# A change to a kernel

A Trainium2 kernel in Tile for eight cores. Each change is traced through the code before it is run; then its result is given, and at the end why.

## The inputs

From the reference program:

~~~python
D_MODEL = 1024
BATCH = 1
SEQ = 512
DEPTH = 1
MIX_WIDTH = D_MODEL
CONV_WIDTH = MIX_WIDTH // 2
CONV_GROUPS = 8
CONV_K = 3
MLSTM_HEADS = 4
MLSTM_V_DIM = (MIX_WIDTH - CONV_WIDTH) // MLSTM_HEADS
MLSTM_QK_DIM = MLSTM_V_DIM // 2
CHUNK = 128
D_FF = 2816
FFN_RESIDUAL_SCALE = 0.5
EPS = 1e-6
NEG_INF = -1e30
IN_SIZES = (CONV_WIDTH, CONV_WIDTH, CONV_WIDTH,
            MLSTM_HEADS * MLSTM_QK_DIM, MLSTM_HEADS * MLSTM_QK_DIM,
            MLSTM_HEADS * MLSTM_V_DIM, MLSTM_HEADS * MLSTM_V_DIM,
            2 * MLSTM_HEADS, 2 * MLSTM_HEADS)
W_IN_COLS = sum(IN_SIZES)
kernel_name = "hybrid_conv_mlstm_macaron_sandwich_encoder"
_drawn_inputs = setup_float32
def setup_float32(seed: int = 0) -> dict:
    key = jax.random.key(0)
    ks = jax.random.split(key, 20)
    H = MLSTM_HEADS
    def nrm(k, shape, scale):
        return jax.random.normal(k, shape, jnp.float32) * scale
    def gain(k, n):
        return 1.0 + 0.05 * jax.random.normal(k, (DEPTH, n), jnp.float32)
    f_bias = jnp.tile(jnp.linspace(3.0, 6.0, H, dtype=jnp.float32), 2)[None, :] + nrm(ks[12], (DEPTH, 2 * H), 0.1)
    return {
        'x': jax.random.normal(ks[0], (BATCH, SEQ, D_MODEL), jnp.float32),
        'norm_ffn1_pre': gain(ks[1], D_MODEL),
        'norm_ffn1_post': gain(ks[2], D_MODEL),
        'w_ffn1_in': nrm(ks[3], (DEPTH, D_MODEL, 2 * D_FF), D_MODEL ** -0.5),
        'w_ffn1_out': nrm(ks[4], (DEPTH, D_FF, D_MODEL), D_FF ** -0.5),
        'norm_mix_pre': gain(ks[5], D_MODEL),
        'norm_mix_post': gain(ks[6], D_MODEL),
        'w_mix_in': nrm(ks[7], (DEPTH, D_MODEL, W_IN_COLS), D_MODEL ** -0.5),
        'conv_w': nrm(ks[8], (DEPTH, CONV_K, CONV_WIDTH), CONV_K ** -0.5),
        'conv_b': nrm(ks[9], (DEPTH, CONV_WIDTH), 0.02),
        'gate_i_bias': nrm(ks[10], (DEPTH, 2 * H), 0.1),
        'gate_f_bias': f_bias,
        'mlstm_norm': gain(ks[11], H * MLSTM_V_DIM),
        'w_mix_out': nrm(ks[13], (DEPTH, MIX_WIDTH, D_MODEL), MIX_WIDTH ** -0.5),
        'norm_ffn2_pre': gain(ks[14], D_MODEL),
        'norm_ffn2_post': gain(ks[15], D_MODEL),
        'w_ffn2_in': nrm(ks[16], (DEPTH, D_MODEL, 2 * D_FF), D_MODEL ** -0.5),
        'w_ffn2_out': nrm(ks[17], (DEPTH, D_FF, D_MODEL), D_FF ** -0.5),
    }
def setup_float32(seed=0):
    import zlib
    import numpy as np
    out = dict(_drawn_inputs(seed))
    spreads = {}
    factors = {'conv_b': 4.499, 'gate_i_bias': 8.0, 'mlstm_norm': 3.206, 'norm_ffn2_post': 3.637}
    for name, (base, spread) in spreads.items():
        noise = np.random.default_rng([zlib.crc32(name.encode()), seed]).standard_normal(out[name].shape)
        drawn = base * np.exp(spread * noise) if base else spread * noise
        out[name] = __import__('jax').numpy.asarray(drawn.astype(out[name].dtype))
    for name, factor in factors.items():
        out[name] = (out[name] * factor).astype(out[name].dtype)
    return out
def setup_inputs():
    return {k: jnp.asarray(v).astype(jnp.bfloat16) for k, v in setup_float32(0).items()}
~~~

## The kernel

This version passes the check below. Parts that the changes do not touch are left out, as marked.

~~~python
from contextlib import contextmanager
import concourse.bass as bass
from concourse import mybir
from concourse.masks import make_identity
BF = mybir.dt.bfloat16
F32 = mybir.dt.float32
I32 = mybir.dt.int32
ALU = mybir.AluOpType
ACT = mybir.ActivationFunctionType
ET = mybir.EngineType
AX = mybir.AxisListType
G8 = [list(range(8))]
EPS = 1e-6
D = 1024
FF = 352
MS = [128, 128, 96]
LNSET = "natural_log_exp_and_others"
SILUSET = "silu_and_others"
DOUBLE = {
    "hT", "sg", "gs", "ur", "pnsq", "pnl", "pnr", "pn_z", "pn_xg", "pn_zg", "rsq", "ur_c", "bg_c", "prsq", "prl", "prr", "pr_g", "pr_xn0", "pr_xn1", "E", "den", "hx", "hh", "hs", "hj",
    "hl", "hr", "yt", "xb", "xf0", "xf1", "cgs", "eo_", "fn_xs", "fn_l", "fn_ss", "fn_r",
}
def input_shard_spec():
    r = ("core_a", "core_b", "hbm")
    return {"w_ffn1_out": (None, r, None), "w_ffn2_out": (None, r, None)}
PARTS = [[(0, 4), (4, 4)], [(0, 4), (4, 2), (6, 2)]]
class K:
    def __init__(self, tc, ins, outs):
        self.tc, self.nc, self.ins, self.out = tc, tc.nc, ins, outs[0]
    def pt(self, tag, shape, dtype=F32):
        return self.psum.tile(shape, dtype, name=f"ps_{tag}", tag=tag, bufs=6 if tag == "big" else 2)
    def wt(self, name, shape, dtype=F32):
        return self.work.tile(shape, dtype, name=name, tag=name, bufs=2 if name in DOUBLE else 1)
    def ct(self, name, shape, dtype=F32):
        return self.const.tile(shape, dtype, name=name)
    def warm(self, n, tag="big", cols=512):
        for _ in range(n):
            p = self.pt(tag, [128, cols])
            self.nc.tensor.matmul(p[:], lhsT=self.onesb[:], rhs=self.wz[:, 0:cols], start=True, stop=True)
    def load_ffn_in(self, name, tile, ks):
        w = self.ins[name]
        for k in ks:
            for gu in range(2):
                src = w[0, 256 * k : 256 * (k + 1), bass.ds(self.pid * FF + gu * 2816, FF)]
                self.nc.sync.dma_start(out=tile[:, 2 * k : 2 * k + 2, gu, :], in_=src.rearrange("(k p) f -> p k f", p=128))
    def load_ffn_out(self, name, tile):
        nc, w = self.nc, self.ins[name]
        nc.sync.dma_start(out=tile[:, 0:2, :], in_=w[0, 0:256, :].rearrange("(k p) f -> p k f", p=128))
        nc.sync.dma_start(out=tile[0:96, 2, :], in_=w[0, 256:352, :])
    def ldx(self, c, hfs):
        for hf in hfs:
            r = 384 - 128 * c if hf else 128 * c
            self.nc.sync.dma_start(out=self.xt[c][hf][:], in_=self.ins["x"][0, r : r + 128, :])
    def load_x(self):
        self.xt = [[self.ct(f"xt{c}{hf}", [128, D], BF) for hf in range(2)] for c in range(2)]
        self.vg = self.ct("vg", [8, 128], BF)
        self.nc.scalar.dma_start(out=self.vg[:], in_=self.ins["norm_ffn1_pre"][0, :].rearrange("(f p) -> f p", p=128))
        self.ldx(0, (0, 1))
    def loads(self):
# ... lines 60 to 72 left out
        nc.gpsimd.memset(vr[:], 0.0)
        rows = ["norm_ffn1_post", "norm_mix_pre", "norm_mix_post", "norm_ffn2_pre", "norm_ffn2_post"]
        for i, n in enumerate(rows):
            nc.gpsimd.dma_start(out=vr[8 * i : 8 * i + 8, :], in_=ins[n][0, :].rearrange("(f p) -> f p", p=128))
        nc.gpsimd.dma_start(out=vr[40:43, :], in_=ins["conv_w"][0, :, bass.ds(self.pidp // 2 * 128, 128)])
# ... lines 78 to 85 left out
        wm = ins["w_mix_in"]
        def cols(dst, col, n):
            nc.sync.dma_start(out=dst, in_=wm[0, :, bass.ds(col, n)].rearrange("(k p) f -> p k f", p=128))
        self.wall = self.ct("wall", [128, 8, 260], BF)
        self.wo = self.ct("wo", [128, 8, 128], BF)
# ... lines 91 to 99 left out
    def loads_late(self):
        nc, h = self.nc, self.h
        nc.vector.memset(self.wo[:, :, 0:1], 0.0)
        nc.vector.memset(self.wmo[:, :, 0:1], 0.0)
        wm = self.ins["w_mix_in"]
        for dst, col in ((self.wo[:], h * 128 + 2560),):
            nc.sync.dma_start(out=dst, in_=wm[0, :, bass.ds(col, 128)].rearrange("(k p) f -> p k f", p=128))
        for j in range(2):
            nc.sync.dma_start(out=self.wmo[:, j, :], in_=self.ins["w_mix_out"][0, bass.ds(h * 128 + 512 * j, 128), :])
    def loads2(self):
        nc = self.nc
        nc.vector.memset(self.w1i[:, :, :, 0:1], 0.0)
        nc.vector.memset(self.w1o[:, :, 0:1], 0.0)
        self.load_ffn_in("w_ffn2_in", self.w1i, range(4))
        self.load_ffn_out("w_ffn2_out", self.w1o)
    def consts(self):
        nc = self.nc
        self.ones = self.ct("ones", [128, 128], F32)
        nc.vector.memset(self.ones[:], 1.0)
        self.onesb = self.ct("onesb", [128, 128], BF)
        nc.vector.memset(self.onesb[:], 1.0)
        self.wz = self.ct("wz", [128, 512], BF)
        nc.vector.memset(self.wz[:], 0.0)
        self.eps = self.ct("eps", [128, 1], F32)
        nc.vector.memset(self.eps[:], EPS)
        self.ident = self.ct("ident", [128, 128], F32)
        self.rev = self.ct("rev", [128, 128], F32)
        for t, pat, base, cm in ((self.ident, 1, 0, -1), (self.rev, 1, -127, 1)):
            nc.gpsimd.affine_select(
                out=t[:], in_=self.ones[:], pattern=[[pat, 128]], compare_op=ALU.is_equal, fill=0.0, base=base, channel_multiplier=cm
            )
        self.identb = self.ct("identb", [128, 128], BF)
        nc.vector.tensor_copy(self.identb[:], self.ident[:])
        self.revb = self.ct("revb", [128, 128], BF)
        nc.vector.tensor_copy(self.revb[:], self.rev[:])
    def setup_small(self):
        nc = self.nc
        self.pidv = nc.vector.partition_id()
        self.half = nc.tensor.partition_id() % 2
        pv = self.pt("small", [128, 64], BF)
        nc.tensor.transpose(pv[:], self.vr[:], self.identb[0:64, 0:64])
        self.vec = self.ct("vec", [128, 64], F32)
        nc.vector.tensor_copy(self.vec[:], pv[:])
        nc.vector.tensor_scalar(self.vec[:, 0:8], self.vec[:, 0:8], 0.5, None, ALU.mult)
        nc.vector.tensor_scalar(self.vec[:, 32:40], self.vec[:, 32:40], 0.5, None, ALU.mult)
        self.vec2 = self.ct("vec2", [128, 8], F32)
        nc.vector.tensor_tensor(self.vec2[:], self.vec[:, 16:24], self.vec[:, 24:32], ALU.mult)
        po = self.pt("small", [128, 8, 64], BF)
        for f in range(8):
            nc.tensor.transpose(po[:, f, :], self.xo[:, 128 * f : 128 * f + 128], self.identb[0:64, 0:64])
        self.xT = [self.ct(f"xT0_{c}", [128, 8, 32], F32) for c in range(2)]
        for c in range(2):
            nc.vector.tensor_copy(self.xT[c][:, :, 0:16], po[:, :, 32 * c : 32 * c + 16])
            nc.vector.tensor_copy(self.xT[c][:, :, 16:32], po[:, :, 32 * c + 16 : 32 * c + 32][:, :, ::-1])
    def setup_mixer(self):
        nc = self.nc
        g = nc.gpsimd
        def sel(dst, src, pat, base, cm):
            g.affine_select(out=dst, in_=src, pattern=[[pat, 128]], compare_op=ALU.is_ge, fill=0.0, base=base, channel_multiplier=cm)
        neg1 = self.ct("neg1", [128, 128], BF)
        g.memset(neg1[:], -1.0)
        self.tri = {}
        for n, st, b in (("U", 1, 0), ("L", -1, 0), ("S", -1, -1)):
            self.tri[n] = self.ct("tri" + n, [128, 128], BF)
            sel(self.tri[n][:], self.onesb[:], st, b, -st)
        self.rowm = {}
        for n, src, st, b, cm in (("X", neg1, 1, 0, -1), ("O", self.onesb, -1, -1, 1), ("Y", neg1, 1, -127, 1)):
            t = self.rowm[n] = self.ct("rowm" + n, [128, 2, 128], BF)
            k = 1 if n == "O" else 0
            sel(t[:, k, :], src[:], st, b, cm)
            g.memset(t[:, 1 - k, :], 1.0 if n == "O" else -1.0)
        self.m32 = self.ct("m32", [128, 32], F32)
        m = self.ct("m32_", [128, 32], F32)
        g.tensor_tensor(m[:], self.ident[:, 0:32], self.ident[:, 32:64], ALU.add)
        g.tensor_tensor(m[:], m[:], self.ident[:, 64:96], ALU.add)
        g.tensor_tensor(m[:], m[:], self.ident[:, 96:128], ALU.add)
        g.tensor_copy(self.m32[:, 0:16], m[:, 0:16])
        g.tensor_copy(self.m32[:, 16:32], m[:, 16:32][:, ::-1])
        self.neg = self.ct("neg", [128, 256], F32)
        g.memset(self.neg[:], -3e38)
        self.e0 = self.ct("e0", [128, 1], F32)
        g.memset(self.e0[:], 0.0)
        g.memset(self.e0[0:1, :], 1.0)
        self.lf = self.ct("g_lf", [128, 3, 3], F32)
        g.memset(self.lf[:], 0.0)
        self.u = self.ct("u", [128, 258], BF)
        g.memset(self.u[:, 0:1], 0.0)
        self.v1 = self.ct("v1", [128, 4, 130], BF)
        g.memset(self.v1[:, :, 128:130], 1.0)
    def setup_mixer2(self):
        nc = self.nc
        h, half = self.pidv // 2, self.pidv % 2
        xsel = [half * 4 + h, (1 - half) * 4 + h]
        self.gb = self.ct("gb", [128, 4], F32)
        for j in range(4):
            c = xsel[j % 2] + 8 * (j // 2)
            nc.vector.tensor_copy(self.wall[:, :, 256 + j : 257 + j], self.wg[:, :, bass.ds(c, 1)])
            nc.vector.tensor_copy(self.gb[:, j : j + 1], self.gball[:, bass.ds(c, 1)])
        self.cw = self.ct("cw", [128, 3], F32)
        nc.vector.tensor_copy(self.cw[:, 0:1], self.vec[:, bass.ds(half * 2 + 40, 1)])
        nc.vector.tensor_copy(self.cw[:, 1:2], self.vec[:, 41:42])
        nc.vector.tensor_copy(self.cw[:, 2:3], self.vec[:, bass.ds(42 - half * 2, 1)])
        self.dg = self.ct("dg", [128, 3, 128], BF)
        for i in range(3):
            nc.gpsimd.tensor_scalar(self.dg[:, i, :], self.identb[:], self.cw[:, i : i + 1], None, ALU.mult)
    def rsqrt_act(self, ss, name, n, shape):
        nc = self.nc
        l = self.wt(name + "l", shape)
        nc.scalar.activation(l[:], ss, ACT.Ln, bias=self.eps[:], scale=1.0 / n)
        r = self.wt(name + "r", shape)
        nc.scalar.activation(r[:], l[:], ACT.Exp, scale=-0.5)
        return r
    def g1(self):
        nc = self.nc
        pg = self.pt("small", [128, 8], BF)
        nc.tensor.transpose(pg[:], self.vg[:], self.identb[0:8, 0:8])
        self.g1c = self.ct("g1c", [128, 8], F32)
        nc.vector.tensor_copy(self.g1c[:], pg[:])
    def transposed(self, c, hfs, plan):
# ... lines 219 to 221 left out
        for hf in hfs:
            idm = self.revb if hf else self.identb
            for f0, n, eng in plan[hf]:
                pt = self.pt("big" if c == 0 else "small", [128, n, 128], BF)
                for f in range(n):
                    nc.tensor.transpose(pt[:, f, :], self.xt[c][hf][:, 128 * (f0 + f) : 128 * (f0 + f) + 128], idm[:])
                parts.append((hf, f0, n, pt, eng))
        for hf, f0, n, pt, eng in parts:
            if eng == "v":
                nc.vector.tensor_tensor(
                    x0n[:, f0 : f0 + n, 128 * hf : 128 * hf + 128],
                    pt[:],
                    self.g1c[:, f0 : f0 + n].unsqueeze(2).broadcast_to([128, n, 128]),
                    ALU.mult,
                )
            else:
                for f in range(n):
                    nc.scalar.activation(
                        x0n[:, f0 + f, 128 * hf : 128 * hf + 128], pt[:, f, :], ACT.Copy, scale=self.g1c[:, f0 + f : f0 + f + 1]
                    )
    def scale_rows(self, c, rs):
        nc = self.nc
        hl = self.wt(f"rs_h{c}", [128, 2, 2], BF)
        nc.vector.tensor_copy(hl[:, 0, :], rs[:])
        nc.vector.tensor_tensor(hl[:, 1, :], rs[:], hl[:, 0, :], ALU.subtract)
        yield
        pr = self.pt("small", [128, 256])
        for hf in range(2):
            for i in range(2):
                nc.tensor.matmul(
                    pr[:, 128 * hf : 128 * hf + 128],
                    lhsT=hl[:, i, hf : hf + 1].broadcast_to([128, 128]),
                    rhs=(self.revb if hf else self.identb)[:],
                    start=i == 0,
                    stop=i == 1,
                )
        yield
        nc.vector.tensor_copy(self.rb[c][:], pr[:])
        yield
    def sums(self, c):
        nc = self.nc
        ss = self.wt("fn_ss", [128, 2])
        j = [self.wt(f"fn_j{hf}", [128, D], BF) for hf in range(2)]
        x0, x1 = self.xt[c]
        nc.vector.tensor_tensor_reduce(
            out=j[1][:], in0=x1[:], in1=x1[:], scale=1.0, scalar=0.0, op0=ALU.mult, op1=ALU.add, accum_out=ss[:, 1:2]
        )
        nc.scalar.activation(j[0][:], x0[:], ACT.Square, accum_out=ss[:, 0:1])
        return self.rsqrt_act(ss[:], "fn_", D, [128, 2])
    def glu(self, j, pg, pu, hT, rb):
        nc = self.nc
        m = MS[j]
        sg = self.wt("sg", [128, 256], F32)
        if rb is None:
            nc.scalar.activation(sg[0:m, :], pg[0:m, :], ACT.Silu)
            nc.vector.tensor_tensor(hT[0:m, j, :], pu[0:m, :], sg[0:m, :], ALU.mult)
        else:
            gs = self.wt("gs", [128, 256], F32)
            ur = self.wt("ur", [128, 256], F32)
            nc.vector.tensor_tensor(gs[0:m, :], pg[0:m, :], rb[0:m], ALU.mult)
            nc.scalar.activation(sg[0:m, :], gs[0:m, :], ACT.Silu)
            nc.vector.tensor_tensor(ur[0:m, :], pu[0:m, :], rb[0:m], ALU.mult)
            nc.vector.tensor_tensor(hT[0:m, j, :], ur[0:m, :], sg[0:m, :], ALU.mult)
    def ffn(self, c, xn, wi, wo, send, kouter=None, rha=False, evac="vsvs", rb=None):
        nc = self.nc
        hT = self.wt("hT", [128, 3, 256], BF)
        if kouter is not None:
            ps = [[self.pt("big", [128, 256]) for _ in range(2)] for _ in range(3)]
            def mm(j, gu, k):
                m = MS[j]
                nc.tensor.matmul(
                    ps[j][gu][0:m, :], lhsT=wi[:, k, gu, 128 * j : 128 * j + m], rhs=xn(k), start=k == 0, stop=k == 7
                )
            for k in range(6):
                for j in range(3):
                    for gu in range(2):
                        mm(j, gu, k)
                if k % 2 == 1:
                    next(kouter)
            for j in range(3):
                for gu in range(2):
                    for k in (6, 7):
                        mm(j, gu, k)
            for j in range(3):
                self.glu(j, ps[j][0], ps[j][1], hT, rb)
            yield
        else:
            for j in range(3):
                m = MS[j]
                pg = self.pt("big", [128, 256])
                pu = self.pt("big", [128, 256])
# ... lines 313 to 320 left out
                yield
        def put(part, f, n, po, eng):
            f -= PARTS[c][part][0]
            if rha:
                src = po.rearrange("p e (s a) -> p e s a", a=32)
                dst = send[part][:, :, 2 * f : 2 * (f + n), :].rearrange("p s (e h) a -> p e s (h a)", h=2)
            else:
                src = po.rearrange("p e (h s a) -> p (e h) s a", h=2, a=16)
                dst = send[part][:, :, 2 * f : 2 * (f + n), :].rearrange("p s f a -> p f s a")
            if eng == "v":
                nc.vector.tensor_copy(dst, src)
            else:
                nc.scalar.copy(dst, src)
        for f2 in range(4):
            part = [i for i, (f, n) in enumerate(PARTS[c]) if f <= 2 * f2 < f + n][0]
            step = 1 if PARTS[c][part][0] == 6 else 2
            for f in range(2 * f2, 2 * f2 + 2, step):
                po = self.pt("big", [128, step, 256])
                for e in range(step):
                    for j in range(3):
                        m = MS[j]
                        nc.tensor.matmul(
                            po[:, e, :], lhsT=wo[0:m, j, 128 * (f + e) : 128 * (f + e) + 128], rhs=hT[0:m, j, :], start=j == 0, stop=j == 2
                        )
                put(part, f, step, po[:], evac[f2] if step == 2 else "vs"[f % 2])
            yield
    @contextmanager
    def exchanges(self, dsts):
        with self.tc.collective(replica_groups=G8, shared_outs=dsts, sems=len(dsts)) as cc:
            self.cc, self.sems = cc, list(cc.sems)
            yield
    def exchange(self, parts, **pattern):
        for d, s in parts:
            sem = self.sems.pop(0)
            n = self.cc.remote_dma_broadcast_einops(d, s, remote_sem=sem, **pattern)
            self.cc.wait_inc(sem, n, acquire=[d])
    def a2a(self, recv, send, g=slice(None)):
        self.exchange(
            [(r[:], s[:].rearrange("p s f a -> p s (f a)")) for r, s in zip(recv[g], send[g])], rearrange="R P S F -> S P R F"
        )
    def reduce8(self, c, recv):
        y = self.pt("small", [128, 8, 32])
        for (f, n), part in zip(PARTS[c], recv):
            for r in range(8):
                self.nc.tensor.matmul(
                    y[:, f : f + n, :],
                    lhsT=self.identb[:],
                    rhs=part[:, r, :].rearrange("p (f a) -> p f a", a=32),
                    start=r == 0,
                    stop=r == 7,
                )
        return y
    def reduce4(self, c, recv):
        y = self.pt("small", [128, 8, 32])
        for g in range(2):
            for hf in range(2):
                for i in range(4):
                    self.nc.tensor.matmul(
                        y[:, 4 * g : 4 * g + 4, 16 * hf : 16 * hf + 16],
                        lhsT=self.identb[:],
                        rhs=recv[g][:, 2 * i + hf, :].rearrange("p (f a) -> p f a", a=16),
                        start=i == 0,
                        stop=i == 3,
                    )
        return y
    def vecb(self, i):
        return self.vec[:, 8 * i : 8 * i + 8].unsqueeze(2).broadcast_to([128, 8, 32])
    def featsum(self, sq):
        ss = self.pt("small", [128, 32])
        for f in range(8):
            self.nc.tensor.matmul(ss[:], lhsT=self.onesb[:], rhs=sq[:, f, :], start=f == 0, stop=f == 7)
        return ss
    def chain_rows(self, c, reduce, recv, gpost, gpre, dst, rows):
        nc = self.nc
        xT = self.xT[c]
        fused = gpost != 0
        if fused:
            xg = self.wt("pn_xg", [128, 8, 32])
            nc.vector.tensor_tensor(xg[:], xT[:], self.vecb(gpre), ALU.mult)
        y = reduce(c, recv)
        sq = self.wt("pnsq", [128, 8, 32], BF)
        nc.scalar.activation(sq[:], y[:], ACT.Square)
        z = self.wt("pn_z", [128, 8, 32])
        if fused:
            zg = self.wt("pn_zg", [128, 8, 32])
            nc.vector.tensor_tensor(zg[:], y[:], self.vec2[:].unsqueeze(2).broadcast_to([128, 8, 32]), ALU.mult)
        nc.vector.tensor_tensor(z[:], y[:], self.vecb(gpost), ALU.mult)
        yield
        ss = self.featsum(sq)
        r = self.rsqrt_act(ss[:], "pn", D, [128, 32])
        xn = [self.wt(f"pr_xn{g}", [128, 4, 32], BF) for g in range(2)]
        x1 = self.xT[c] = self.ct(f"x1_{c}_{gpost}", [128, 8, 32])
        def make_x1():
            nc.vector.tensor_tensor(z[:], z[:], r[:].unsqueeze(1).broadcast_to([128, 8, 32]), ALU.mult)
            nc.vector.tensor_tensor(x1[:], z[:], xT[:], ALU.add)
        if not fused:
            make_x1()
        for g in range(2):
            fs = slice(4 * g, 4 * g + 4)
            if fused:
                nc.vector.tensor_tensor(zg[:, fs, :], zg[:, fs, :], r[:].unsqueeze(1).broadcast_to([128, 4, 32]), ALU.mult)
                nc.vector.tensor_tensor(xn[g][:], zg[:, fs, :], xg[:, fs, :], ALU.add)
            else:
                gv = self.vec[:, 8 * gpre + 4 * g : 8 * gpre + 4 * g + 4].unsqueeze(2).broadcast_to([128, 4, 32])
                nc.vector.tensor_tensor(xn[g][:], x1[:, fs, :], gv, ALU.mult)
        if fused:
            make_x1()
        for g in range(2):
            if fused:
                self.exchange([(dst[g], xn[g][:].rearrange("p f a -> p (f a)"))], repeat="R P F -> S P R F")
            else:
                self.exchange([(dst[g], xn[g][:].rearrange("p f (h a) -> p (f h) a", a=16))], repeat="R P F a -> S P F (R a)")
            yield
        sq = self.wt("prsq", [128, 8, 32], BF)
        nc.scalar.activation(sq[:], x1[:], ACT.Square)
        yield
        ss = self.featsum(sq)
        r = self.rsqrt_act(ss[:], "pr", D, [128, 32])
        self.exchange([(rows[:], r[:])], repeat="R P F -> S P R F")
        yield
    def chain(self, c, reduce, recv, gpost, gpre, rsqrt, dst, last=False):
        nc = self.nc
        y = reduce(c, recv)
        sq = self.wt("pnsq", [128, 8, 32], BF)
        nc.scalar.activation(sq[:], y[:], ACT.Square)
        z = self.wt("pn_z", [128, 8, 32])
        nc.vector.tensor_tensor(z[:], y[:], self.vecb(gpost), ALU.mult)
        yield
        ss = self.featsum(sq)
        r = rsqrt(ss[:], "pn", D, [128, 32])
        rb = r[:].unsqueeze(1).broadcast_to([128, 8, 32])
        nc.vector.tensor_tensor(z[:], z[:], rb, ALU.mult)
        if last:
            xb = self.wt("xb", [128, 8, 32], BF)
            nc.vector.tensor_tensor(xb[:, :, 0:16], z[:, :, 0:16], self.xT[c][:, :, 0:16], ALU.add)
            nc.vector.tensor_tensor(xb[:, :, 16:32][:, :, ::-1], z[:, :, 16:32], self.xT[c][:, :, 16:32], ALU.add)
            yield
            pf = self.pt("small", [32, 8, 128], BF)
# ... lines 459 to 461 left out
            nc.vector.tensor_copy(xf[0][:], pf[:, 0:4, :].rearrange("p f c -> p (f c)"))
            nc.scalar.copy(xf[1][:], pf[:, 4:8, :].rearrange("p f c -> p (f c)"))
            out = self.out
            self.exchange([(dst[g][:], xf[g][:]) for g in range(2)], repeat="R P F -> S P R F")
            for g in range(2):
                o = out[0, 128 * c : 128 * c + 128, 512 * g : 512 * g + 512].rearrange("(r a) d -> a r d", a=16)
                nc.sync.dma_start(out=o, in_=dst[g][0:16, :, :])
                o = out[0, 384 - 128 * c : 512 - 128 * c, 512 * g : 512 * g + 512].rearrange("(r a) d -> a r d", a=16)
                nc.sync.dma_start(out=o[:, ::-1, :], in_=dst[g][16:32, :, :])
            yield
            return
        x1 = self.ct(f"x1_{c}_{gpost}", [128, 8, 32])
        nc.vector.tensor_tensor(x1[:], z[:], self.xT[c][:], ALU.add)
        self.xT[c] = x1
        yield
        sq = self.wt("prsq", [128, 8, 32], BF)
        nc.scalar.activation(sq[:], x1[:], ACT.Square)
        xg = self.wt("pr_g", [128, 8, 32])
        nc.vector.tensor_tensor(xg[:], x1[:], self.vecb(gpre), ALU.mult)
        yield
        ss = self.featsum(sq)
        r = rsqrt(ss[:], "pr", D, [128, 32])
        xn = [self.wt(f"pr_xn{g}", [128, 4, 32], BF) for g in range(2)]
        for g in range(2):
# ... lines 486 to 488 left out
        yield
        self.exchange([(dst[g], xn[g][:].rearrange("p f a -> p (f a)")) for g in range(2)], repeat="R P F -> S P R F")
        yield
    def last(self, c, recv, gpost, dst):
        nc = self.nc
        x = self.pt("small", [128, 256], BF)
# ... lines 495 to 499 left out
        self.warm(3)
        for (f, n), part in zip(PARTS[c], recv):
            for r in range(8):
                nc.tensor.matmul(
                    y[:, f : f + n, :], lhsT=self.identb[:], rhs=part[:, r, :].rearrange("p (f a) -> p f a", a=32), start=r == 0, stop=r == 7
                )
        sq = self.wt("pnsq", [128, 8, 32], BF)
        nc.scalar.activation(sq[:], y[:], ACT.Square)
        yg = self.wt("la_y", [128, 8, 32], BF)
        gv = self.vecb(gpost)
        nc.vector.tensor_tensor(yg[:, :, 0:16], y[:, :, 0:16], gv[:, :, 0:16], ALU.mult)
        nc.vector.tensor_tensor(yg[:, :, 16:32][:, :, ::-1], y[:, :, 16:32], gv[:, :, 16:32], ALU.mult)
        self.warm(1)
        ss = self.featsum(sq)
        sc = self.wt("la_s", [128, 1])
        j = self.wt("la_j", [128, 32])
        nc.vector.tensor_tensor_reduce(out=j[:], in0=ss[:], in1=self.m32[:], scale=1.0, scalar=0.0, op0=ALU.mult, op1=ALU.add, accum_out=sc[:])
        r = self.rsqrt_act(sc[:], "la", D, [128, 1])
        t = self.pt("small", [128, 256], BF)
        for f in range(8):
            nc.tensor.transpose(t[32 * (f // 2) : 32 * (f // 2) + 32, 128 * (f % 2) : 128 * (f % 2) + 128], yg[:, f, :], self.identb[:])
        xf = self.wt("la_o", [128, 256], BF)
        nc.vector.scalar_tensor_tensor(xf[:], t[:], r[:], xt[:], ALU.mult, ALU.add)
        self.exchange([(dst[q][:], xf[32 * q : 32 * q + 32, :]) for q in range(4)], repeat="R P F -> S P R F")
        for q in range(4):
            cs = slice(256 * q, 256 * q + 256)
            o = self.out[0, 128 * c : 128 * c + 128, cs].rearrange("(r a) d -> a r d", a=16)
            nc.sync.dma_start(out=o, in_=dst[q][0:16, :, :])
            o = self.out[0, 384 - 128 * c : 512 - 128 * c, cs].rearrange("(r a) d -> a r d", a=16)
            nc.scalar.dma_start(out=o[:, ::-1, :], in_=dst[q][16:32, :, :])
    def own(self, c, k):
        return self.xm[c][k // 4][:, bass.ds(self.half + 2 * (k % 4), 1), :].rearrange("p h t -> p (h t)")
    def oth(self, c, k):
        return self.xm[c][k // 4][:, bass.ds(2 * (k % 4) + 1 - self.half, 1), :].rearrange("p h t -> p (h t)")
    def rows(self, c, half, ps=slice(None)):
        return self.rw[c][ps, :, bass.ds(half * 16, 16)]
    def mx_vkq(self, c):
        nc = self.nc
        po = self.pt("big", [128, 196])
        pv = self.pt("big", [128, 132])
        p = self.pt("big", [128, 128])
        for ks in (range(4), range(4, 8)):
            if ks[0]:
                yield
            for k in ks:
                nc.tensor.matmul(po[:], lhsT=self.oth(c, k), rhs=self.wall[:, k, 64:260], start=k == 0, stop=k == 7)
            for k in ks:
                nc.tensor.matmul(pv[:], lhsT=self.own(c, k), rhs=self.wall[:, k, 128:260], start=k == 0, stop=k == 7)
            for k in ks:
                nc.tensor.matmul(p[:], lhsT=self.wall[:, k, 0:128], rhs=self.own(c, k), start=k == 0, stop=k == 7)
        yield
        half = self.pidv % 2
        s3 = lambda t: t.rearrange("p (r a) -> p r a", a=16)
        rc = self.rc[c] = self.ct(f"rc{c}", [128, 2])
        dj = self.wt("dj", [128, 128])
        for i, hf in enumerate((half, 1 - half)):
            nc.vector.tensor_tensor_reduce(
                out=s3(dj[:]), in0=self.rows(c, hf), in1=s3(self.ident[:]), scale=1.0, scalar=0.0, op0=ALU.mult, op1=ALU.add, accum_out=rc[:, i : i + 1]
            )
        nc.vector.scalar_tensor_tensor(self.Gt[:, 2 + c, :], po[:, 192:196], rc[:, 1:2], self.gb[:], ALU.mult, ALU.add)
        nc.vector.scalar_tensor_tensor(self.Gt[:, c, :], pv[:, 128:132], rc[:, 0:1], self.gb[:], ALU.mult, ALU.add)
        yield
        nc.vector.tensor_tensor(s3(self.kT[:, c, :]), s3(p[64:128, :]), self.rows(c, half, slice(64, 128)), ALU.mult)
        nc.vector.scalar_tensor_tensor(s3(self.qT[:, c, :]), s3(p[0:64, :]), 0.125, self.rows(c, half, slice(0, 64)), ALU.mult, ALU.mult)
        yield
        nc.scalar.activation(self.v1[:, 2 + c, 0:128], po[:, 64:192], ACT.Copy, scale=rc[:, 1:2])
        nc.scalar.activation(self.v1[:, c, 0:128], pv[:, 0:128], ACT.Copy, scale=rc[:, 0:1])
        nc.scalar.activation(self.kO[:, c, :], po[:, 0:64], ACT.Copy, scale=rc[:, 1:2])
        nc.gpsimd.tensor_scalar(self.nrc[:, c : c + 1], rc[:, 0:1], -1.0, None, ALU.mult)
        yield
    def mx_conv_mm(self, c):
        nc = self.nc
        n = 129 if c else 128
        half = self.pidp % 2
        rsq = self.wt("rsq", [128, 129])
        s3 = lambda t: t.rearrange("p (r a) -> p r a", a=16)
        nc.gpsimd.tensor_tensor(s3(rsq[:, 0:128]), self.rows(c, half), self.rows(c, half), ALU.mult)
        if c:
            o = self.rw[c][:, 7, bass.ds(31 - 16 * half, 1)]
            nc.gpsimd.tensor_tensor(rsq[:, 128:129], o, o, ALU.mult)
        pa = self.pt("big", [128, 129])
# ... lines 581 to 605 left out
    def mx_conv_taps(self):
        pcv = self.pt("small", [128, 256])
        for i in range(3):
            self.nc.tensor.matmul(pcv[:], lhsT=self.dg[:, i, :], rhs=self.u[:, i : i + 256], start=i == 0, stop=i == 2)
        def evac(t):
            self.nc.vector.scalar_tensor_tensor(
                self.ycT[:, t, :], pcv[:, 128 * t : 128 * t + 128], self.vec[:, 43:44], self.bgs[:, t, :], ALU.add, ALU.mult
            )
        return evac
# ... lines 615 to 625 left out
        nc.scalar.activation(so, so, ACT.Exp, scale=-1.0)
        yield
    def mixer_alloc(self):
        self.Gt = self.ct("Gt", [128, 4, 4])
        self.rw = [self.ct(f"rw{c}", [128, 8, 32]) for c in range(2)]
        self.rc = [None, None]
        self.nrc = self.ct("nrc", [128, 2])
        self.kO = self.ct("kO", [128, 2, 64])
        self.kT = self.ct("kT", [64, 2, 128], BF)
        self.qT = self.ct("qT", [64, 2, 128], BF)
        self.bgs = self.ct("bgs", [128, 2, 128])
        self.ycT = self.ct("ycT", [128, 2, 128], BF)
        self.so = self.ct("so", [128, 2, 128])
        self.ymT = self.ct("ymT", [128, 2, 128], BF)
    def mixer(self, send):
# ... lines 641 to 670 left out
        def col(t, *ix):
            return t[(slice(None),) + ix].broadcast_to([128, 128])
        def row_i(blocks, d, idm):
            r = self.pt("big", [128, 256])
            for i, b in enumerate(blocks):
                for hl in range(2):
                    nc.tensor.matmul(
                        r[:, 128 * i : 128 * i + 128], lhsT=col(ih, hl, b, slice(d, d + 1)), rhs=idm[:], start=i + hl == 0, stop=False
                    )
            return r
        def row_f(r, n, g, k1, c1, c2):
            m = self.rowm[n]
            for hl in range(2):
                nc.tensor.matmul(
                    r[:, 128 * k1 : 128 * k1 + 128], lhsT=col(lh, hl, g, slice(c1, c1 + 1)), rhs=m[:, 1 if n == "O" else 0, :], start=False, stop=False
                )
            for hl in range(2):
                nc.tensor.matmul(
                    r[:], lhsT=col(lh, hl, g, slice(c2, c2 + 1)), rhs=m[:].rearrange("p k t -> p (k t)"), start=False, stop=hl == 1
                )
# ... lines 691 to 695 left out
        B = self.pt("small", [128, 3, 2])
# ... lines 697 to 710 left out
        SX = self.wt("SX", [128, 2, 128])
        SY = self.wt("SY", [128, 2, 128])
        for dst, st in ((SX, 1), (SY, -1)):
# ... lines 714 to 716 left out
        MX = self.wt("MX", [128, 256])
        MY = self.wt("MY", [128, 256])
# ... lines 719 to 730 left out
        def expb(e, src, bias):
            nc.scalar.activation(e, src, ACT.Exp, bias=bias, scale=-1.0)
        EX = self.wt("EX", [128, 3, 128])
        EY = self.wt("EY", [128, 3, 128])
# ... lines 735 to 739 left out
        nc.scalar.copy(Bs[:, 0:2], B[:, 0, ::-1])
        nc.scalar.copy(Bs[:, 2:4], B[:, 1, :])
        expb(EY[:, 0, :], MYn[:, 0:128], a[:, 2:3])
        expb(EY[:, 1:3, :].rearrange("p b t -> p (b t)"), MYn, a[:, 3:4])
# ... lines 744 to 748 left out
        PX = self.wt("PX", [128, 3, 128], BF)
        PY = self.wt("PY", [128, 3, 128], BF)
        def pmul(P, E, S, off):
            nc.vector.scalar_tensor_tensor(P[:, 0:3:2, :], E[:, 0:3:2, :], 1.0, S[:], ALU.min, ALU.mult)
            nc.vector.scalar_tensor_tensor(P[:, 1, :], E[:, 1, :], 1.0, off, ALU.min, ALU.mult)
# ... lines 754 to 761 left out
        for i in range(2):
            nc.tensor.matmul(Mc[:, i : i + 1], lhsT=MX[:, 128 * i : 128 * i + 128], rhs=self.e0[:], start=True, stop=True)
        C = self.pt("small", [64, 130])
        for c in range(2):
            nc.tensor.matmul(C[:], lhsT=kw[:, c, :], rhs=v1[:, 2 + c, :], start=c == 0, stop=c == 1)
        Cs = self.wt("Cs", [64, 130], BF)
        nc.scalar.copy(Cs[:], C[:])
        for i in range(2):
            nc.tensor.matmul(Mc[:, 2 + i : 3 + i], lhsT=mj[:, i, :], rhs=self.ones[:, 0:1], start=True, stop=True)
        next(cm)
        em = self.wt("em", [128, 2, 2])
        emf = em[:].rearrange("p d t -> p (d t)")
        nc.vector.tensor_tensor(emf, Mc[:], Bs[:], ALU.add)
        nc.scalar.activation(emf, emf, ACT.Exp, scale=-1.0)
        pns = []
        for t in range(2):
# ... lines 778 to 781 left out
            if t == 0:
                ys.insert(0, (PY[:, 0, :], v1[:, 0, :]))
            else:
                xs.append((PX[:, 2, :], v1[:, 1, :]))
            for d, l in ((0, xs), (1, ys)):
# ... lines 787 to 789 left out
        T = range(2)
# ... lines 791 to 796 left out
        for t in T:
# ... lines 798 to 801 left out
            nc.vector.reciprocal(den[t][:], den[t][:])
        nc.scalar.activation(hx[0][:], pns[0][:, 0, 0:128], ACT.Copy, scale=den[0][:, 0:1])
        next(cm)
        po1 = self.mx_o(1)
        next(po1)
        taps = self.mx_conv_taps()
        nc.scalar.activation(hx[1][:], pns[1][:, 0, 0:128], ACT.Copy, scale=den[1][:, 0:1])
        next(cm)
        for t in T:
            nc.vector.scalar_tensor_tensor(hh[t][:], pns[t][:, 1, 0:128], den[t][:, 1:2], hx[t][:], ALU.mult, ALU.add)
        nc.vector.tensor_tensor_reduce(
            out=hj[1][:], in0=hh[1][:], in1=hh[1][:], scale=1.0, scalar=0.0, op0=ALU.mult, op1=ALU.add, accum_out=hs[1][:]
        )
        nc.scalar.activation(hj[0][:], hh[0][:], ACT.Square, accum_out=hs[0][:])
        hr = [None, None]
        next(po1)
        hl = [self.wt("hl", [128, 1]) for t in T]
        hr = [self.wt("hr", [128, 1]) for t in T]
        for t in T:
            nc.scalar.activation(hl[t][:], hs[t][:], ACT.Ln, bias=self.eps[:], scale=1.0 / 128)
            next(po1)
            nc.scalar.activation(hr[t][:], hl[t][:], ACT.Exp, scale=-0.5)
        py = [None, None]
        pos = []
        for t in T:
            taps(t)
            nc.vector.scalar_tensor_tensor(yt[t][:], hh[t][:], hr[t][:], self.so[:, t, :], ALU.mult, ALU.mult)
            for g in range(2):
                po = self.pt("big", [128, 4, 128])
                for e in range(4):
                    f = 4 * g + e
                    nc.tensor.matmul(po[:, e, :], lhsT=self.wmo[:, 0, 128 * f : 128 * f + 128], rhs=self.ycT[:, t, :], start=e == 0, stop=False)
                pos.append(po)
            py[t] = self.pt("small", [128, 128], BF)
            nc.tensor.transpose(py[t][:], yt[t][:], self.identb[:])
        for t in T:
            nc.vector.tensor_scalar(self.ymT[:, t, :], py[t][:], self.vec[:, 44:45], None, ALU.mult)
        for t in T:
            for g in range(2):
                po = pos[2 * t + g]
                for e in range(4):
                    f = 4 * g + e
                    nc.tensor.matmul(po[:, e, :], lhsT=self.wmo[:, 1, 128 * f : 128 * f + 128], rhs=self.ymT[:, t, :], start=False, stop=e == 3)
                src = po[:].rearrange("p e (s a) -> p e s a", a=16)
                dst = send[t][g][:].rearrange("p s f a -> p f s a")
                if g == 0:
                    nc.vector.tensor_copy(dst, src)
                else:
                    nc.scalar.copy(dst, src)
            self.a2a(self.rm[t], send[t])
            self.warm(1, "small")
    def run(self):
        tc, nc = self.tc, self.nc
        with tc.sbuf_pool(name="const", bufs=1) as self.const, tc.sbuf_pool(name="work", bufs=1) as self.work, tc.psum_pool(
            name="psum", bufs=1
        ) as self.psum, tc.manual_schedule(engines={ET.PE, ET.Activation, ET.DVE, ET.Pool, ET.SP}):
            self.body()
    def body(self):
# ... lines 860 to 867 left out
        self.x0n = [self.ct(f"x0n{c}", [128, 8, 256], BF) for c in range(2)]
        self.xm = [[self.ct(f"xm{c}{g}", [128, 8, 128], BF) for g in range(2)] for c in range(2)]
        send = [[self.ct(f"s{c}{f}", [128, 8, 2 * n, 16], BF) for f, n in PARTS[c]] for c in range(2)]
        recv = [[self.ct(f"r{c}{f}", [128, 8, 32 * n], BF) for f, n in PARTS[c]] for c in range(2)]
        sm = [[self.ct(f"sm{c}{g}", [128, 8, 4, 16], BF) for g in range(2)] for c in range(2)]
        self.rm = [[self.ct(f"rm{c}{g}", [128, 8, 64], BF) for g in range(2)] for c in range(2)]
        x2 = [[self.x0n[c][:, 4 * g : 4 * g + 4, :].rearrange("p k t -> p (k t)").rearrange("p (r x) -> p r x", r=8) for g in range(2)] for c in range(2)]
        fin = [[self.ct(f"fin{c}{g}", [32, 8, 256 * c + 512 * (1 - c)], BF) for g in range(2 + 2 * c)] for c in range(2)]
        self.mixer_alloc()
        def drain(g):
            for _ in g:
                pass
        def steps(g, n):
            for _ in range(n):
                next(g)
        rb2 = self.ct("rb2", [128, 8, 32])
        everything = lambda *ts: [t for x in ts for t in (everything(*x) if isinstance(x, list) else [x[:]])]
        with self.exchanges(everything(recv, self.xm, self.rw)):
            self.warm(4)
            self.warm(1, cols=256)
            self.g1()
            self.rb = [self.ct(f"rb{c}", [128, 256], F32) for c in range(2)]
            self.transposed(0, (0, 1), [[(0, 4, "v"), (4, 4, "s")], [(0, 2, "v"), (2, 2, "s"), (4, 4, "v")]])
            rs0 = self.sums(0)
            def between():
                yield
                sr = self.scale_rows(0, rs0)
                next(sr)
                self.transposed(1, (0,), [[(0, 8, "v")]])
                rs1 = self.sums(1)
                nc.scalar.preload_act_table_set(SILUSET)
                yield
                next(sr)
                next(sr)
                self.transposed(1, (1,), [[], [(0, 8, "v")]])
                self.sr1 = self.scale_rows(1, rs1)
                next(self.sr1)
                yield
            f0 = self.ffn(0, lambda k: self.x0n[0][:, k, :], self.w1i, self.w1o, send[0], between(), rb=self.rb[0])
            f = self.ffn(1, lambda k: self.x0n[1][:, k, :], self.w1i, self.w1o, send[1], evac="vsss", rb=self.rb[1])
            next(f0)
            steps(f, 1)
            next(self.sr1)
            next(self.sr1)
            steps(f, 3)
            drain(f0)
            self.a2a(recv[0], send[0])
            self.setup_small()
            self.setup_mixer()
            self.setup_mixer2()
            self.loads_late()
            ch = self.chain_rows(0, self.reduce8, recv[0], 0, 1, [d[:] for d in self.xm[0]], self.rw[0])
            steps(f, 2)
            nc.scalar.preload_act_table_set(LNSET)
            next(ch)
            steps(f, 1)
            next(ch)
            steps(f, 1)
            self.a2a(recv[1], send[1], slice(0, 1))
            steps(f, 1)
            self.a2a(recv[1], send[1], slice(1, 2))
            steps(f, 1)
            self.a2a(recv[1], send[1], slice(2, 3))
            next(ch)
            next(ch)
            p0 = self.mx_vkq(0)
            self.warm(1)
            next(ch)
            self.warm(3)
            next(p0)
            ch = self.chain_rows(1, self.reduce8, recv[1], 0, 1, [d[:] for d in self.xm[1]], self.rw[1])
            next(ch)
            next(p0)
            next(ch)
            next(ch)
            next(ch)
            cm = self.mx_conv_mm(0)
            next(p0)
            steps(cm, 3)
            po0 = self.mx_o(0)
            next(po0)
            next(ch)
            self.warm(4, "small")
            drain(p0)
            drain(cm)
            drain(po0)
        with self.exchanges(everything(self.rm, x2, rb2, recv, fin)):
            self.mixer(sm)
            c0 = self.chain_rows(0, self.reduce4, self.rm[0], 2, 3, x2[0], rb2)
            c1 = self.chain(1, self.reduce4, self.rm[1], 2, 3, self.rsqrt_act, x2[1])
            self.warm(4)
            next(c0)
            self.warm(1)
            next(c0)
            next(c1)
            self.warm(3)
            next(c0)
            next(c1)
            self.warm(2)
            next(c0)
            next(c0)
            def xk(c):
                return lambda k: x2[c][k // 4][:, :, 32 * (k % 4) : 32 * (k % 4) + 32]
            f0 = self.ffn(0, xk(0), self.w1i, self.w1o, send[0], rha=True, rb=rb2[:].rearrange("p r a -> p (r a)"))
            f = self.ffn(1, xk(1), self.w1i, self.w1o, send[1], rha=True, evac="vsss")
            next(c1)
            steps(f0, 1)
            next(c1)
            next(c1)
            self.xb1 = self.ct("xb1", [128, 8, 32], BF)
            nc.gpsimd.tensor_copy(self.xb1[:, :, 0:16], self.xT[1][:, :, 0:16])
            nc.gpsimd.tensor_copy(self.xb1[:, :, 16:32][:, :, ::-1], self.xT[1][:, :, 16:32])
            nc.scalar.preload_act_table_set(SILUSET)
            steps(f0, 5)
            steps(f, 1)
            drain(f0)
            self.a2a(recv[0], send[0])
            ch = self.chain(0, self.reduce8, recv[0], 4, None, self.rsqrt_act, fin[0], last=True)
            steps(f, 5)
            nc.scalar.preload_act_table_set(LNSET)
            next(ch)
            steps(f, 1)
            next(ch)
            steps(f, 1)
            self.a2a(recv[1], send[1], slice(0, 1))
            steps(f, 1)
            self.a2a(recv[1], send[1], slice(1, 2))
            steps(f, 1)
            self.a2a(recv[1], send[1], slice(2, 3))
            next(ch)
            self.last(1, recv[1], 4, fin[1])
def kernel(tc, ins, outs):
    K(tc, ins, outs).run()
~~~

## The check

Each version is built for the chip and then run in the instruction-level simulator with its race detector on. The run must end, and the outputs must be finite and agree with the reference within bounds. A version can fail by a data race, a semaphore race, a deadlock, NaN or inf, wrong values, a read of memory that it has not written, or a refusal by the build. The simulator fills memory that was never written with NaN and refuses most reads of bytes that still belong to an earlier tile. Tile gives a tile its slot at its first write; tiles of one tag take their slots in the order in which the code first writes them, while other ready work may be reordered; a deadlock over slots is found when the kernel is built.

## Change 1, to the kernel above

~~~diff
--- before.py
+++ after.py
@@ -149,8 +149,8 @@
             nc.tensor.transpose(po[:, f, :], self.xo[:, 128 * f : 128 * f + 128], self.identb[0:64, 0:64])
         self.xT = [self.ct(f"xT0_{c}", [128, 8, 32], F32) for c in range(2)]
         for c in range(2):
-            nc.vector.tensor_copy(self.xT[c][:, :, 0:16], po[:, :, 32 * c : 32 * c + 16])
-            nc.vector.tensor_copy(self.xT[c][:, :, 16:32], po[:, :, 32 * c + 16 : 32 * c + 32][:, :, ::-1])
+            nc.scalar.copy(self.xT[c][:, :, 0:16], po[:, :, 32 * c : 32 * c + 16])
+            nc.scalar.copy(self.xT[c][:, :, 16:32], po[:, :, 32 * c + 16 : 32 * c + 32][:, :, ::-1])
     def setup_mixer(self):
         nc = self.nc
         g = nc.gpsimd
@@ -263,10 +263,13 @@
         ss = self.wt("fn_ss", [128, 2])
         j = [self.wt(f"fn_j{hf}", [128, D], BF) for hf in range(2)]
         x0, x1 = self.xt[c]
-        nc.vector.tensor_tensor_reduce(
-            out=j[1][:], in0=x1[:], in1=x1[:], scale=1.0, scalar=0.0, op0=ALU.mult, op1=ALU.add, accum_out=ss[:, 1:2]
-        )
         nc.scalar.activation(j[0][:], x0[:], ACT.Square, accum_out=ss[:, 0:1])
+        if c:
+            nc.scalar.activation(j[1][:], x1[:], ACT.Square, accum_out=ss[:, 1:2])
+        else:
+            nc.vector.tensor_tensor_reduce(
+                out=j[1][:], in0=x1[:], in1=x1[:], scale=1.0, scalar=0.0, op0=ALU.mult, op1=ALU.add, accum_out=ss[:, 1:2]
+            )
         return self.rsqrt_act(ss[:], "fn_", D, [128, 2])
     def glu(self, j, pg, pu, hT, rb):
         nc = self.nc
@@ -390,7 +393,7 @@
         for f in range(8):
             self.nc.tensor.matmul(ss[:], lhsT=self.onesb[:], rhs=sq[:, f, :], start=f == 0, stop=f == 7)
         return ss
-    def chain_rows(self, c, reduce, recv, gpost, gpre, dst, rows):
+    def chain_rows(self, c, reduce, recv, gpost, gpre, dst, rows, vsq=False):
         nc = self.nc
         xT = self.xT[c]
         fused = gpost != 0
@@ -399,7 +402,10 @@
             nc.vector.tensor_tensor(xg[:], xT[:], self.vecb(gpre), ALU.mult)
         y = reduce(c, recv)
         sq = self.wt("pnsq", [128, 8, 32], BF)
-        nc.scalar.activation(sq[:], y[:], ACT.Square)
+        if vsq:
+            nc.vector.tensor_tensor(sq[:], y[:], y[:], ALU.mult)
+        else:
+            nc.scalar.activation(sq[:], y[:], ACT.Square)
         z = self.wt("pn_z", [128, 8, 32])
         if fused:
             zg = self.wt("pn_zg", [128, 8, 32])
@@ -914,9 +920,8 @@
             self.a2a(recv[0], send[0])
             self.setup_small()
             self.setup_mixer()
-            self.setup_mixer2()
             self.loads_late()
-            ch = self.chain_rows(0, self.reduce8, recv[0], 0, 1, [d[:] for d in self.xm[0]], self.rw[0])
+            ch = self.chain_rows(0, self.reduce8, recv[0], 0, 1, [d[:] for d in self.xm[0]], self.rw[0], vsq=True)
             steps(f, 2)
             nc.scalar.preload_act_table_set(LNSET)
             next(ch)
@@ -928,6 +933,7 @@
             self.a2a(recv[1], send[1], slice(1, 2))
             steps(f, 1)
             self.a2a(recv[1], send[1], slice(2, 3))
+            self.setup_mixer2()
             next(ch)
             next(ch)
             p0 = self.mx_vkq(0)
~~~

### Trace

1. The hunks, in the diff's order.
 - `setup_small`: four copies of `po` (PSUM, tag "small", [128,8,64] bf16) into `xT0_0` and `xT0_1` move from VectorE to ScalarE.
 - `sums`: for c=1 the square sum of `x1` into `ss[:, 1:2]` moves to ScalarE. For c=0 it stays on VectorE but is now written after the ScalarE square.
 - `chain_rows` signature: a new parameter `vsq=False`.
 - `chain_rows` body: with `vsq`, `sq` ("pnsq", bf16 SBUF) comes from `nc.vector.tensor_tensor(sq[:], y[:], y[:], ALU.mult)`, where `y` is the tile returned by `reduce`.
 - `body`: `setup_mixer2()` is removed from its place after `setup_mixer()`; the first `chain_rows(0, ...)` receives `vsq=True`; `setup_mixer2()` reappears after the third slice of `a2a(recv[1], ...)`.

2. `setup_small` copies. The lines are `nc.scalar.copy(self.xT[c][:, :, 0:16], po[:, :, 32 * c : 32 * c + 16])` and the reversed one.
 - For c=0 the reads are columns 0..15 and 31..16 of each f; for c=1 they are 32..47 and 63..48. Together they cover all 64 columns, and the two writes cover all 32 columns of each `xT[c]`.
 - `po` takes 8*64*2 = 1024 bytes, within one 2 KiB bank. ScalarE may read PSUM in bf16 at an element-aligned address, and it writes fp32 to SBUF.
 - Could ScalarE read before the transposes finish? The dependency runs through the tile `po`, and Tile generates the cross-engine wait.
 - Could ScalarE now hold up PE in a cycle? The transposes need `self.xo` and `identb`. Neither is produced by a ScalarE instruction placed after these copies; the load of `xo` is in left-out lines and is unchanged. The next "small" tile waits for the release of `pv` or `po`, whose readers are VectorE (`vec`) and these copies, all earlier in order. No cycle shows.

3. `sums`, for c=0 and then c=1.
 - For c=0, `ss[:, 0:1]` is written by ScalarE and `ss[:, 1:2]` by VectorE, as before; only the trace order is swapped. `rsqrt_act(ss[:], ...)` reads both columns after both writes.
 - For c=1, both columns are written by ScalarE `activation(..., ACT.Square, accum_out=...)`, and Ln on the same engine reads them next. Is the same-engine accumulator result stale? Under the Trainium skill's vector page, an unguarded accumulator read by the next op is stale on silicon, but a semaphore removes it. Here `accum_out` is a traced operand, and Tile emits the waits for traced dependencies.
 - `fn_j1` has one slot. Its c=0 writer is VectorE and its c=1 writer is ScalarE; a release dependency orders the second write after the first. `x1` is `xt[1][1]`, loaded by the same path as before.
 - The table set: Square was already used on ScalarE at this point, between the same Ln and Exp calls, and `preload_act_table_set(SILUSET)` still follows.

4. `chain_rows(0, self.reduce8, recv[0], 0, 1, ..., vsq=True)`. Where does `y` live?
 - `reduce8` begins with `y = self.pt("small", [128, 8, 32])`, and `pt` is `self.psum.tile(...)`. So `y` is a PSUM tile, fp32, 256 columns, 1024 bytes in one bank, written by identity matmuls: for part (0,4) r=0..7, then for part (4,4) r=0..7.
 - It is returned unchanged, so `y[:]` inside `chain_rows` is that PSUM tile.

5. The new instruction: `nc.vector.tensor_tensor(sq[:], y[:], y[:], ALU.mult)`. in0 is PSUM, in1 is PSUM, and the output is bf16 SBUF.
 - Is this a legal operand pair? The Trainium skill's PSUM page states that a VectorE instruction may take at most one tensor input from PSUM, and that given two the chip reads the second as zeros and reports no error.
 - Does an exemption apply? The page exempts pointer scalars and the inputs of the MATCH_VALUE_LOAD pairs. `tensor_tensor` takes two full [128,8,32] tensor inputs, so neither applies. That both inputs name the same address is not listed as an exemption either.
 - The other VectorE lines on PSUM in the printed code each carry one PSUM input. `z` reads `y[:]` and `self.vecb(gpost)`, which is the SBUF tile `vec`. `zg` reads `y[:]` and `vec2`. In `last`, `in0=ss[:]` is PSUM and `in1=self.m32[:]` is SBUF. In the mixer, `emf` reads `Mc[:]` and `Bs[:]`, after `nc.scalar.copy(Bs[:, 0:2], B[:, 0, ::-1])` has moved `B` out of PSUM.
 - So this instruction breaks an operand rule of VectorE.

6. The consequence, in two forms.
 - If the build or its operand check enforces the rule, the instruction is refused before anything runs.
 - If it does not and the simulator follows the chip, in1 is 0 and `sq` = y*0 = 0 in all 256 columns. `featsum` then gives ss = 0, and `rsqrt_act` gives exp(-0.5*ln(0/1024 + 1e-6)) = 1000. `z` is multiplied by 1000 instead of by the inverse rms, and `x1 = z + xT` is finite but dominated by a wrongly scaled term. That reaches `xm[0]`, the mixer and the output: wrong values. No NaN follows, since EPS keeps Ln finite.
 - A simulator that simply evaluates y*y would give the right numbers. The printed lines do not decide which of the three applies.

7. The moved `setup_mixer2()`. Which reads need its results?
 - It writes `gb`, `cw`, `dg` and `wall[:, :, 256:260]`.
 - The first printed reads of `wall` and `gb` are in `mx_vkq(0)`: `p0 = self.mx_vkq(0)` is created after the new place, and its first matmul, `rhs=self.wall[:, k, 64:260]`, runs at `next(p0)`, later still. `dg` is read in `mx_conv_taps`, inside the mixer. `cw` is read by `setup_mixer2` itself.
 - Its sources `vec`, `pidv`, `identb`, `wg` and `gball` are set earlier; `wg` and `gball` are in left-out lines that did not move.
 - Between the old and the new place run `loads_late`, `steps(f, ...)`, two steps of `ch` and the a2a calls. `chain_rows` reads `vec` and `xT`, and `ffn` reads `w1i`, `w1o` and `hT`. None reads the four results.
 - `self.vec` is not rewritten in between. No wait disappears with the move, since each one follows from a traced tile access.

8. PSUM pressure. `vsq` adds no tile. `y` now has only VectorE readers in this call (`sq` and `z`; gpost = 0, so `fused` is False), and it is released after them. For `chain_rows(1, ...)` and the rm chains `vsq` stays False, so `sq` stays on ScalarE. The "pnsq" slot count (2, in DOUBLE) is unchanged.

9. Weighing. Steps 2, 3, 7 and 8 close. Step 5 is a certain breach of an operand rule on every schedule, since `y` is plainly PSUM in both inputs. It would be met first as a build refusal if the builder checks PSUM operands; failing that, as wrong values from a zeroed second operand. A refusal comes earliest and fits a rule of this kind best, so the forecast is that the build refuses the two-PSUM-input `tensor_tensor`, with wrong values as the second possibility.

Verdict before the run: the build refuses it (chance of passing: 12 in 100).

### Result

The version was refused by the build.

~~~text
AssertionError: tensor_tensor: in0 and in1 cannot both be in PSUM; an instruction reads at most one non-scalar input from PSUM (copy one to SBUF first)
~~~

## Trying a fix

Step 5 found it: `in0 and in1` of the message are both `y[:]`, the PSUM tile of `reduce8`, in the `vsq` line. One operand must come from SBUF; `z`, rewritten just afterwards, can hold that copy. No other printed VectorE line pairs two PSUM inputs.

~~~diff
--- before.py
+++ after.py
@@ -403,9 +403,10 @@
         y = reduce(c, recv)
         sq = self.wt("pnsq", [128, 8, 32], BF)
+        z = self.wt("pn_z", [128, 8, 32])
         if vsq:
-            nc.vector.tensor_tensor(sq[:], y[:], y[:], ALU.mult)
+            nc.vector.tensor_copy(z[:], y[:])
+            nc.vector.tensor_tensor(sq[:], y[:], z[:], ALU.mult)
         else:
             nc.scalar.activation(sq[:], y[:], ACT.Square)
-        z = self.wt("pn_z", [128, 8, 32])
         if fused:
             zg = self.wt("pn_zg", [128, 8, 32])
~~~

The square now reads `y` from PSUM and an exact fp32 copy from `z` in SBUF, so the operand rule holds. Tile orders the later overwrite of `z` after that read. No tile, tag or byte is added. The remaining risk is a fault behind the refusal, in the moved `setup_mixer2()` or the ScalarE copies, since the build had not reached the run; their traced dependencies look sound, so a pass is likely. Chance of passing: 90 in 100.

The patched version passed the check.

The run confirms that the two-operand rule was the only obstacle the check met, in the simulator and not on a chip. The patch cures the fault and keeps the whole change, at the price of one more VectorE instruction in front of the square. "No other printed VectorE line" partly rests on left-out lines: those that define `xt` in `last`, those that allocate `Bs`, `hx` and `hh` in the mixer and those that pass `off` to `pmul` are not shown. No hunk was tested alone.

## Why change 1 failed

The deciding rule is in the Trainium skill's PSUM page: a VectorE instruction takes at most one tensor input from PSUM, and using the same tile twice is not exempt. Before the change, `nc.scalar.activation(sq[:], y[:], ACT.Square)` squared the tile with a single tensor input, and the `z` line paired it with the SBUF tile `vec`.

On a chip. The build refuses this version, so no program exists and nothing reaches a chip.

The trace in hindsight. The forecast was right. Step 5 decided it, after step 4 had followed `y` to `self.psum.tile(...)`. Step 6 left open whether the build enforces the rule; it does, so the zeroed operand and its factor 1000 were not run. Steps 2 and 7 rested in part on left-out lines (the loads of `xo`, `wg` and `gball`) and said so. The patched version keeps the moved `setup_mixer2()`, the ScalarE copies, the new `sums` and the `vsq` square on VectorE, so what steps 2, 3, 7 and 8 closed passed the check together.

To carry over. When an elementwise square or product moves from ScalarE to VectorE `tensor_tensor`, trace both inputs to their pool: if both are PSUM tiles, even the same tile twice, the build refuses the instruction.
